# A change to a kernel

A Trainium2 kernel in raw Bass. Each change is traced through the code before it is run; then its result is given, and at the end why.

## The inputs

From the reference program:

~~~python
D_MODEL = 1024
BATCH = 1
SEQ = 2048
DEPTH = 1
CTX_LEN = 256
GRID_W = 64
D_MIX = D_MODEL
HEAD_DIM = 64
D_POOL = D_MIX // 4
D_RWKV = (D_MIX - D_POOL) // 2
D_HGRN = D_MIX - D_POOL - D_RWKV
POOL_WINDOWS = (2, 4, 8, 16)
N_POOL_GROUPS = len(POOL_WINDOWS)
POOL_GROUP = D_POOL // N_POOL_GROUPS
H_RWKV = D_RWKV // HEAD_DIM
H_HGRN = D_HGRN // HEAD_DIM
LORA_W = 64
LORA_A = 64
N_DIR = 2
HGRN_CHUNK = 32
D_RWKV_IN = 3 * D_RWKV + N_DIR * (LORA_W + LORA_A)
D_IN = D_POOL + D_RWKV_IN + 2 * D_HGRN + N_DIR * D_HGRN + D_MIX
ALPHA = float((2 * DEPTH) ** 0.25)
BETA = float((8 * DEPTH) ** -0.25)
LN_EPS = 1e-5
GN_EPS = 64e-5
RMS_EPS = 1e-6
DEPTH_2 = 2
INNER = D_MODEL
A_WIDTH = INNER // 2
B_WIDTH = INNER - A_WIDTH
B_HEADS = B_WIDTH // HEAD_DIM
B_KV_HEADS = B_HEADS // 4
KV_WIDTH = B_KV_HEADS * HEAD_DIM
CONV_WIDTH = 31
Q_BLOCK = 128
ROPE_THETA = 10000.0
C_WIDTH = INNER // 2
C_GROUPS = 4
C_GROUP_DIM = C_WIDTH // C_GROUPS
D_WIDTH = INNER - C_WIDTH
NA_ROWS = 8
def setup_inputs(seed=0):
    out = dict(first_inputs(seed))
    for name, value in second_inputs(seed + 1).items():
        if name != "x":
            out[name + "_2"] = value
    return out
def setup_inputs(seed=0):
    import zlib
    import numpy as np
    out = dict(_drawn_inputs(seed))
    spreads = {}
    factors = {'ctx': 3.826,
     'c_ctx': 3.764,
     'mod_b': 3.835,
     'pool_scale': 4.452,
     'rwkv_w_up': 3.406,
     'rwkv_a0': 8.0,
     'rwkv_gn_g': 7.727,
     'rwkv_gn_b': 8.0,
     'hgrn_norm_g': 7.279,
     'ln_b': 2.872,
     'ctx_2': 4.484,
     'ab_b_ada_2': 8.0,
     'ab_norm_g_2': 8.0,
     'ab_conv_b_2': 8.0,
     'ab_ln_g_2': 8.0,
     'ab_ln_b_2': 8.0,
     'ab_q_norm_g_2': 8.0,
     'ab_k_norm_g_2': 8.0,
     'cd_b_ada_2': 8.0,
     'cd_norm_g_2': 6.981,
     'cd_rpb_2': 8.0}
    for name, (base, spread) in spreads.items():
        noise = np.random.default_rng([zlib.crc32(name.encode()), seed]).standard_normal(out[name].shape)
        drawn = base * np.exp(spread * noise) if base else spread * noise
        out[name] = jnp.asarray(drawn.astype(out[name].dtype))
    for name, factor in factors.items():
        out[name] = (out[name] * factor).astype(out[name].dtype)
    return out
~~~

## The kernel

This version passes the check below. Parts that the changes do not touch are left out, as marked.

~~~python
from contextlib import ExitStack
import numpy as np
import concourse.bass as bass
from concourse import mybir
from concourse.alu_op_type import AluOpType as ALU
F32 = mybir.dt.float32
F32R = mybir.dt.float32r
ACT = mybir.ActivationFunctionType
AX = mybir.AxisListType.X
ds = bass.ds
P = 128
D = 1024
KT = D // P
SEQ = 2048
CTX = 256
T = SEQ + CTX
NT = 512
HD = 64
# ... lines 19 to 26 left out
    def sb(self, name, shape, dt=F32):
        return self.ctx.enter_context(self.nc.sbuf_tensor(f"{self.name}_{name}", list(shape), dt))
    def banks(self, n):
        return [self.ctx.enter_context(self.nc.psum_tensor(f"{self.name}_bank{i}", [P, NT], F32)) for i in range(n)]
    def sem(self, name):
        self.all_sems.append(self.nc.alloc_semaphore(f"{self.name}_{name}"))
        return self.all_sems[-1]
    def sems(self, name, n):
        return [self.sem(f"{name}{i}") for i in range(n)]
class Chain:
    def __init__(self, eng, sem):
        self.eng, self.sem, self.done, self.base, self.n = eng, sem, 0, 0, 0
# ... lines 39 to 48 left out
QUARTERS = [slice(32 * n, 32 * n + 2) for n in range(4)]
# ... lines 50 to 121 left out
def project_rwkv(nc, s, hT, wv, out, chunks_lat, first_part, row0, shift, w0, w_up, a0, a_up, k_k, k_a, r_k, head_ones, seg, R, E, bonusT, saved):
    W = 2 * P
# ... lines 124 to 130 left out
    CHUNKS = chunks_lat + [(SEQ, CTX)]
# ... lines 132 to 143 left out
    w_sb = s.sb("w0", [P, KT, P])
# ... lines 145 to 162 left out
    side = [s.ctx.enter_context(nc.psum_tensor(f"{s.name}_side{x}", [P, NT], F32)) for x in range(3)]
# ... lines 164 to 168 left out
        s.sem(x) for x in ("arrays_ready", "stored", "bon_ready", "bon_full", "bon_sum", "bon_out"))
    def halves(x):
        return x[:].rearrange("p (c t) -> p c t", t=P)
    with nc.Block() as block:
# ... lines 173 to 350 left out
        def _(dve):
            made = [0]
# ... lines 353 to 362 left out
            def taps(i):
                m, cc = ITEMS[i]
                ends = [x for x, there in ((0, cc in (0, SEQ // W)), (W + 1, cc >= SEQ // W - 1)) if there]
# ... lines 366 to 374 left out
                for lot in ((0, 1), (2,) if m else (2, 3, 4)):
# ... lines 376 to 380 left out
                    at = {}
                    for x in range(3):
                        for j in lot:
                            dst, t, src = dsts[j], 3 * j + m if j < 3 else 6 + j, raw[j][:, x:x + W]
# ... lines 385 to 400 left out
            def main(i):
# ... lines 402 to 428 left out
                for d in range(2):
                    dve.wait_ge(exps, 2 * i + d + 1)
                    dve.wait_ge(step, aa)
                    at = HD - 1 if d == 0 else 0
                    ends = arr[d][:, :, 1, :].rearrange("p c (a t) -> p c a t", t=HD)[:, :, :, at]
                    s0 = step_of(d, 2 * cc)
                    dst = e[:, 2 * m + d, s0:s0 + 2, :] if d == 0 else e[:, 2 * m + d, s0 - 1:s0 + 1, :]
# ... lines 436 to 466 left out
def norm_project(nc, name, x_lat, x_ctx, mod, gain, w, out, groups, ident, eps, later=(), conv=None, rwkv=None):
    NLAT, NCTX = SEQ // P, CTX // P
    TILES = [(x_lat, n, 0, n * P) for n in range(NLAT)] + [(x_ctx, n, 1, SEQ + n * P) for n in range(NCTX)]
    N = len(TILES)
# ... lines 471 to 477 stand in the diff
        hT = [s.sb(f"hT_{part}", [P, KT, T], F32R) for part in ("high", "low")]
        COLS = [(m, with_ctx) for m0, count, with_ctx in groups for m in range(m0, m0 + count)]
        if conv:
            COLS[0:8] = [(half * 4 + t, True) for t in range(4) for half in (1, 0)]
        wv = w.rearrange("(k p) n -> p k n", p=P)
        def weight_tiles():
            tiles = [s.sb(f"w{u}", [P, KT, P]) for u in range(2)]
            parts = [[s.sb(f"w{u}_{part}", [P, KT, P], F32R) for part in ("high", "low")] for u in range(2)]
            return tiles, parts, s.sems("w_full", 2), s.sem("w_high"), s.sem("w_split")
        EARLY = 1 if later else 2
        if later:
# ... lines 489 to 491 left out
            w_full, w_high, w_split = s.sems("w0_full", 2), s.sem("w0_high"), s.sem("w0_split")
# ... lines 493 to 497 left out
        if EARLY:
            eo, e_out = [] if later else [s.sb(f"eo{u}", [P, NT]) for u in range(NO)], s.sems("e_out", NO)
# ... lines 500 to 504 left out
        with ExitStack() as ctx1:
            s1 = Scope(nc, ctx1, name + "n")
            if EARLY:
                e_banks = s1.banks(2 * EARLY)
                e_ps = [e_banks[2 * e:2 * e + 2] for e in range(EARLY)]
                e_full, e_free = s1.sems("e_full", EARLY), s1.sems("e_free", EARLY)
            idn = s1.sb("idn", [P, P])
# ... lines 512 to 518 left out
            summed, eps_set, h_part = s1.sem("summed"), s1.sem("eps_set"), s1.sem("h_part")
            ag = [s1.sb(f"ag{u}", [P, 2]) for u in range(2)]
            va = [s1.sb(f"va{u}", [P, 1]) for u in range(2)]
            sd = [s1.sb(f"sd{u}", [P, 1]) for u in range(2)]
            hf = [s1.sb(f"h{u}", [P, KT, P]) for u in range(2)]
            if later:
                w_sb, eo = [hf[0]], [s1.sb("eo", [P, NT])]
            ps = [ctx1.enter_context(nc.psum_tensor(f"{name}n_tr{u}", [P, KT, P], F32)) for u in range(2)]
# ... lines 527 to 538 stand in the diff
            const_in, fac_ready, chain = s1.sem("const_in"), s1.sem("fac_ready"), s1.sem("chain")
            x_full, xn_full = s1.sems("x_full", NX), s1.sem("xn_full")
            var_ready, sd_ready = s1.sem("var_ready"), s1.sem("sd_ready")
            tr_full, h_full = s1.sem("tr_full"), s1.sem("h_full")
            NCONST = 5 if gain is None else 6
            with nc.Block() as block:
                @block.sync
                def _(sp):
                    def load_x(t):
                        src, n, _, _ = TILES[t]
                        if t >= NX:
                            sp.wait_ge(xn_full, t - NX + 1)
# ... lines 551 to 559 stand in the diff
                    load_x(0)
                    for n in range(EARLY):
                        m = COLS[n][0]
                        sp.dma_start(w_sb[n][:], wv[:, :, m * P:(m + 1) * P]).then_inc(w_full[n], 16)
                    sp.dma_start(idn[:], ident).then_inc(const_in, 16)
# ... lines 565 to 573 left out
                    for t in range(1, NX):
                        load_x(t)
                    for t in range(N):
                        if t < len(PIECES):
                            load_piece(t)
# ... lines 579 to 585 stand in the diff
                            sp.wait_ge(w_split, n - 1)
                            m = COLS[n][0]
                            sp.dma_start(w_sb[n % 2][:], wv[:, :, m * P:(m + 1) * P]).then_inc(w_full[n % 2], 16)
                @block.tensor
# ... lines 590 to 602 stand in the diff
                        t0, cnt = CHUNKS[c]
                        if h == 0:
                            pe.wait_ge(w_split, e + 1)
# ... lines 606 to 608 left out
                        for k in range(h * KT // SHARES, (h + 1) * KT // SHARES):
                            mm = split_product(nc, e_ps[e][c % 2][:, 0:cnt], [a[:, k, :] for a in w_part[e]],
                                               [a[:, k, t0:t0 + cnt] for a in hT], k == 0, k == KT - 1)
                        if h == SHARES - 1:
                            mm.then_inc(e_full[e], 1)
# ... lines 614 to 633 left out
                def _(act):
                    def root(t):
# ... lines 636 to 638 left out
                        else:
                            act.wait_ge(x_full[t % NX], (t // NX + 1) * 16)
# ... lines 641 to 644 left out
                            nc.scalar.activation(xn[t % 2][:], x[t % NX][:], ACT.Square, accum_out=va[t % 2][:]).then_inc(summed, 1)
                            act.wait_ge(summed, t + 1)
                            nc.scalar.activation(sd[t % 2][:], va[t % 2][:], ACT.Sqrt, bias=eps_col[:], scale=1.0 / D).then_inc(sd_ready, 1)
                    def load_x(t):
                        src, n, _, _ = TILES[t]
# ... lines 650 to 715 left out
                def _(pool):
# ... lines 717 to 727 left out
                    for t in range(N):
                        to = slice(TILES[t][3], TILES[t][3] + P)
# ... lines 730 to 733 left out
                        split_high(nc.gpsimd, hT[0][:, :, to], hf[t % 2][:]).then_inc(high_ready, 1)
                        pool.wait_ge(high_ready, t + 1)
                        split_low(nc.gpsimd, hT[1][:, :, to], hf[t % 2][:], hT[0][:, :, to]).then_inc(split, 1)
                        if 2 <= t < 2 + len(PIECES):
                            send(t - 2)
                    for u in range(3 if later else 0):
                        pool.wait_ge(mo_out[u], 16 * len(range(u, len(PIECES), 3)))
                @block.vector
                def _(dve):
                    link = Chain(dve, chain)
                    def stats(t):
                        u = t % 2
                        dve.wait_ge(x_full[t % NX], (t // NX + 1) * 16)
# ... lines 747 to 757 left out
                    def normal(t):
# ... lines 759 to 763 left out
                        if gain is None:
                            n = nc.vector.tensor_scalar(xn[u][:], x[t % NX][:], ag[u][:, 0:1], sd[u][:], ALU.subtract, ALU.mult)
                        else:
# ... lines 767 to 773 stand in the diff
                            link(nc.vector.tensor_tensor(rows, mp[q % 2][part, 0:PIECES[q][2]], rows, ALU.add))
                        nc.vector.tensor_tensor(rows, mp[q % 2][QUARTERS[3], 0:PIECES[q][2]], rows, ALU.add).then_inc(mo_full, 1)
                    def early_out(c):
# ... lines 777 to 838 left out
        if conv:
            conv_w, conv_b, conv_out = conv
            K, R, HALF = conv_w.shape[0], conv_w.shape[0] // 2, SEQ // 2
            PARTS = [[(0, HALF, 0, HALF + R, R, 0)], [(HALF, HALF, HALF - R, SEQ, 0, 0), (SEQ, CTX, SEQ, CTX, R, HALF + 2 * R)]]
            SPAN = [HALF, HALF + 2 * R + CTX]
# ... lines 844 to 851 left out
            wt, cb = s.sb("wt", [P, 4, K]), s.sb("cb", [P, 4])
# ... lines 853 to 857 left out
        with nc.Block() as block:
            @block.sync
            def _(sp):
# ... lines 861 to 872 left out
                def keep_taps(i):
                    t, half = GROUPS[i]
                    sp.wait_ge(tap_done, TAPS[i + 1])
                    for t0, n, _, _, _, base in PARTS[half]:
                        at = base
# ... lines 878 to 1016 left out
def out_project(nc, name, yT, zT, w, parts, kind, gain, bias):
# ... lines 1018 to 1020 left out
    with ExitStack() as ctx:
# ... lines 1022 to 1046 left out
        rows = [(gate, gate_r[g]) for g, (_, gate, _, _, _) in enumerate(parts)]
# ... lines 1048 to 1050 left out
        with nc.Block() as block:
# ... lines 1052 to 1133 left out
            def _(dve):
# ... lines 1135 to 1140 left out
                def finish(t):
# ... lines 1142 to 1150 left out
                    dst = o if kind == "plain" else r
# ... lines 1152 to 1187 left out
class Pooling:
    ROWS, W = SEQ // HD, HD
# ... lines 1190 to 1258 left out
MT_R = D_R // P
CH = T // P
# ... lines 1261 to 1266 left out
def rwkv_scan(nc, R, E, masks, levels, eye, ident, YR):
    C = HD
    NG = MT_R
    NU = 2 * NG
    NCX, NLT = CTX // P, SEQ // P
# ... lines 1272 to 1279 stand in the diff
    FIRST_HALF, SECOND_HALF = 3 * NG, 3 * NG + 1
    FRONTS_AT = 3
    with ExitStack() as ctx:
# ... lines 1283 to 1291 stand in the diff
        S = [s.sb(f"S{a}", [P, NG, 2, HD]) for a in range(2)]
        mk = s.sb("mk", [P, 2, 6, C])
        lv = s.sb("lv", [P, LV, 2, 2, P])
        ey = s.sb("ey", [P, P])
        idn = s.sb("idn", [P, P])
        e = s.sb("e", [P, NU, 2 * CH])
        inv = [ctx.enter_context(nc.psum_tensor(f"rsc_inv{x}", [P, 2, NT], F32)) for x in range(2)]
        db = ctx.enter_context(nc.psum_tensor("rsc_db", [P, 2, NT], F32))
# ... lines 1300 to 1308 stand in the diff
        def item(i):
            n, j = divmod(i, NI)
            lev, g = divmod(j, NG)
            return n, lev + 1, g
        def taken(i):
            return i // NI * (NI - NG) + min(i % NI, NI - NG)
        def emitted(n):
            return max(0, n - NCX)
        def front_banks(f):
            return (inv[0], inv[1], db, gram, db, gram)[f] if f < NU else gram
# ... lines 1319 to 1328 stand in the diff
            return flat[:, X_AL * P:X_AL * P + 6 * C].rearrange("p (a t) -> p a t", a=2)[:, :, 0:C]
        with nc.Block() as block:
            @block.sync
            def _(sp):
# ... lines 1333 to 1346 stand in the diff
                    sp.dma_start(dst[:], src).then_inc(const_in, 16)
                for u in range(2, NU):
                    load(0, u)
                for n in range(1, 3):
                    for u in range(NU):
                        load(n, u)
                for n in range(NS):
                    if n + 3 < NS:
                        for u in range(NU):
                            if u % 2 == 0:
                                sp.wait_ge(pq_ready, NG * n + u // 2 + 1)
# ... lines 1358 to 1364 left out
                for b in range(2):
                    sp.wait_ge(y_out[b], 32 * len([n for n in range(NCX, NS) if n % 2 == b]))
            @block.gpsimd
            def _(pool):
# ... lines 1369 to 1390 stand in the diff
                pool.wait_ge(const_in, 16 * 5)
                for n in range(NS):
                    scaled(n, 0)
                    scaled(n, 1)
                    for u in range(NU):
# ... lines 1396 to 1399 left out
            def _(pe):
                def mm(out, l, r, start=True, stop=True):
                    return nc.tensor.matmul(out, l, r, start=start, stop=stop)
                def turned(n, u):
                    f = n * NU + u
                    x, to = X[n % 3][u], front_banks(f)
                    pe.wait_ge(xe_ready, f + 1)
                    if f >= NU:
                        pe.wait_ge(m4_done, f)
# ... lines 1409 to 1428 stand in the diff
                    tk, wt, d = TK[n % 2][g], W[n % 2][g], inv[i % 2]
                    if lev == 1:
                        pe.wait_ge(start_ready, n * NU + 2 * g + 2)
                        pe.wait_ge(tl_done, n * NU + 2 * g + 2)
                    else:
                        pe.wait_ge(w_ready, i - NG + 1)
                    if i >= 2:
                        if item(i - 2)[1] == LV - 1:
                            pe.wait_ge(w_ready, i - 1)
                        else:
# ... lines 1439 to 1465 stand in the diff
                    pe.wait_ge(w_ready, n * NI + NI - NG + g + 1)
                    if g:
                        pe.wait_ge(gy_ready, n * NG + g)
                    elif n:
                        pe.wait_ge(st_ready, 2 * n)
                        if emitted(n):
                            pe.wait_ge(y_ready, 2 * emitted(n))
                    for h in range(2):
# ... lines 1474 to 1505 stand in the diff
                        pe.wait_ge(gy_ready, n * NG + NG)
                        if n:
                            pe.wait_ge(st_ready, 2 * n)
                    else:
                        pe.wait_ge(st_ready, 2 * n + 1)
                    for g in range(NG):
                        for u in range(2):
                            cp = x if u == 0 else 1 - x
                            for q in HEADS:
                                at = g * P + u * HD
                                last = mm(db[q, 0, at:at + HD], PQ[g][q, u, cp, 0, :], S[x][q, g, u, :])
                    last.then_inc(st_full, 1)
# ... lines 1518 to 1521 left out
                    for g in range(NG):
                        for u in range(2):
                            cp = x if u == 0 else 1 - x
                            for q in HEADS:
                                at = g * P + u * HD
                                last = mm(db[q, 1, at:at + HD], S[x][q, g, u, :], PQ[g][q, u, cp, 1, :])
                    last.then_inc(y_full, 1)
# ... lines 1529 to 1535 left out
                for n in range(NS + 1):
                    for j in range(NI):
# ... lines 1538 to 1548 left out
                        if j >= FRONTS_AT and n + 1 < NS:
                            u, part = divmod(j - FRONTS_AT, 2)
                            (turned, grams)[part](n + 1, u)
            @block.scalar
            def _(act):
# ... lines 1554 to 1561 stand in the diff
                    k = 2 if lev == 1 else 1
                    nc.scalar.copy(TK[n % 2][g][:, K_Z:K_Z + k, :, :].rearrange("p a u t -> p u a t"),
# ... lines 1564 to 1570 stand in the diff
                act.wait_ge(const_in, 16 * 5)
                for u in range(NU):
                    turned(0, u)
                for n in range(NS + 1):
                    for j in range(NI):
                        if n < NS:
# ... lines 1577 to 1579 left out
                        if j >= FRONTS_AT and n + 1 < NS and (j - FRONTS_AT) % 2 == 0:
                            turned(n + 1, (j - FRONTS_AT) // 2)
            @block.vector
            def _(dve):
# ... lines 1584 to 1606 stand in the diff
                        src = db[:, :, u * P:(u + 1) * P].rearrange("p c (a t) -> p c a t", a=2)
                        plus = X[n % 3][2 * g + u][:, X_I:X_RH + 1:X_RH - X_I, :].rearrange("p a (c t) -> p c a t", c=2)
                        last = nc.vector.tensor_tensor(PQ[g][:, u, :, :, :], src, plus, ALU.add)
                    last.then_inc(pq_ready, 1)
                def state(n, x):
                    dve.wait_ge(st_full, 2 * n + x + 1)
                    dve.wait_ge(gy_ready, n * NG + NG)
# ... lines 1614 to 1621 left out
                    to = Y[n % 2][:, :, 0::3, :] if x == 0 else Y[n % 2][:, :, 1:3, :]
                    gy = GY[:, :, 1::6, :] if x == 0 else GY[:, :, 5:2:-2, :]
                    nc.vector.tensor_tensor(to, ys, gy, ALU.add).then_inc(y_ready, 1)
# ... lines 1625 to 1638 left out
def hgrn(nc, PT, q0, i0, z0, masks, ident, head_ones, YH):
    LV = 6
    HALF = SEQ // 2
    NLT, NCX = SEQ // P, CTX // P
    HU = HALF // P
    PHASES = [(m, d) for m in range(MT_R) for d in range(2)]
    NP = len(PHASES)
    WALK = [sorted(range(CH), key=lambda c: step_of(d, c)) for d in range(2)]
    NU = NP * CH
    ORDER = ((0, 1), (1, 0))
    LEAD, NK = 3, 5
    PAIRS = LV // 2
    MC = 2 * PAIRS * HD
    REGIONS = (slice(0, HALF), slice(HALF, SEQ), slice(SEQ, T))
    BLOCKS = [T >> (j + 1) for j in range(LV - 1)]
    STARTS = [sum(BLOCKS[:j]) for j in range(LV)]
    with ExitStack() as ctx:
# ... lines 1656 to 1661 left out
        LVL = [s.sb(f"lv{u}", [P, LV, HALF]) for u in range(2)]
        mk, idn = s.sb("mk", [P, 2, MC]), s.sb("idn", [P, P])
        ones = s.sb("ones", [P, P])
        KI = [s.sb(f"KI{u}", [P, 3, P]) for u in range(NK)]
        PR = [s.sb(f"P{u}", [P, 2, MC]) for u in range(2)]
        S = [s.sb(f"S{u}", [P, HD]) for u in range(6)]
        Y = [s.sb(f"Y{u}", [P, HALF]) for u in range(2)]
        sc = [ctx.enter_context(nc.psum_tensor(f"hg_sc{u}", [P, 2, NT], F32)) for u in range(2)]
        yb = ctx.enter_context(nc.psum_tensor("hg_yb", [P, 2, NT], F32))
        tb = [ctx.enter_context(nc.psum_tensor(f"hg_tb{u}", [P, NT], F32)) for u in range(2)]
# ... lines 1672 to 2041 left out
def head_norm(nc, name, items, mean_ones, gather, spread, rope=None, before=None, later=None):
# ... lines 2043 to 2045 left out
        NI, SLOTS, W, NG = len(items), 3, SEQ // 8, 8
# ... lines 2047 to 2049 left out
        for it in items:
# ... lines 2051 to 2059 left out
        inv = [s.sb(f"inv{u}", [P, W]) for u in range(2)]
# ... lines 2061 to 2064 left out
        first = before[0](nc, ctx, *before[1], banks[4:8])
        MC = 384
        PIECES = [c * MC for c in range(4, 3 * D // MC)] if later else []
# ... lines 2068 to 2281 left out
    CHUNKS = [(c * NT, NT) for c in range(4)] + [(SEQ, CTX)]
# ... lines 2283 to 2287 left out
        self.rows = yT[0:self.NTL * P, :].rearrange("(t p) n -> p t n", p=P)
        self.y = [s.sb(f"y{c}", [P, self.NTL, NT]) for c in range(len(self.CHUNKS))]
        self.sq = [s.sb(f"sq{u}", [P, self.NTL, NT]) for u in range(2)]
        self.inv = [s.sb(f"inv{u}", [P, NT]) for u in range(2)]
# ... lines 2292 to 2455 left out
        idn, one = s.sb("idn", [P, P]), s.sb("one", [P, HD])
# ... lines 2457 to 2484 left out
        z_full, o_free, rec_ready, y_ready, y_out = s.sem("z_full"), s.sem("o_free"), s.sem("rec_ready"), s.sem("y_ready"), s.sems("y_out", 2)
# ... lines 2486 to 2964 left out
def neighbours(nc, QKV, rpb, one_hot, ident, yT, row0):
    NH, QT, ROW = 8, SEQ // P, 64
    R, NDC, NDD = 8, 31, 16
# ... lines 2968 to 2974 left out
    with ExitStack() as ctx:
# ... lines 2976 to 2978 left out
        idn = s.sb("idn", [P, P])
        rp = s.sb("rp", [64, NH, NDD])
        raw = s.sb("raw", [P, 64])
        const_in, filled, rp_ready, prod, taken = (s.sem(n) for n in ("const_in", "filled", "rp_ready", "prod", "taken"))
# ... lines 2983 to 2986 left out
        NS = len(STEPS)
# ... lines 2988 to 2999 left out
        ta, tb = (ctx.enter_context(nc.psum_tensor(f"na_t{n}", [P, NT], F32)) for n in "ab")
# ... lines 3001 to 3259 left out
def program(nc, a, out):
# ... lines 3261 to 3265 left out
    R, E = scratch("rwkv_chunks", (CH, MT_R, 2, P, 5, P)), scratch("rwkv_ends", (P, 6, 2 * CH))
# ... lines 3267 to 3269 left out
    later = [(a["c_2"], a["c_ctx_2"], a["ab_w_ada_2"][0], a["ab_b_ada_2"][0], mods[1]),
             (a["c_2"], a["c_ctx_2"], a["cd_w_ada_2"][0], a["cd_b_ada_2"][0], mods[2]),
             (a["c"], a["c_ctx"], a["mod_w"][0], a["mod_b"][0], mods[0])]
# ... lines 3273 to 3277 left out
    items = []
    for m in range(MT_R):
        r = slice(m * P, (m + 1) * P)
        items.append(dict(w=SEQ, a=YR[0, r, :], b=YR[1, r, :], center=1, eps=64e-5, gain=a["rwkv_gn_g"][0, r],
                          bias=a["rwkv_gn_b"][0, r], plus=bonus[r, :], rotate=0, out=y1[(2 + m) * P:(3 + m) * P, 0:SEQ]))
        items.append(dict(w=SEQ, a=YH[r, :], b=None, center=0, eps=1e-6, gain=a["hgrn_norm_g"][0, r],
                          bias=None, plus=None, rotate=0, out=y1[(5 + m) * P:(6 + m) * P, 0:SEQ]))
# ... lines 3285 to 3290 left out
    items, q_gain, k_gain = [], a["ab_q_norm_g_2"][0], a["ab_k_norm_g_2"][0]
# ... lines 3292 to 3308 left out
def constants():
# ... lines 3310 to 3328 left out
    lv = np.zeros((P, 2, 7, P), f)
    for d in range(2):
        for j in range(7):
            b = 2 ** j
            late_t, late_s = t % (2 * b) >= b, s % (2 * b) >= b
            lv[:, d, j] = (s // (2 * b) == t // (2 * b)) & ((late_t & ~late_s) if d == 0 else (~late_t & late_s))
    spots = [[lv[0:HD, :, 2 * i + (x != half), 0:HD] for x in range(2) for i in range(3)] for half in range(2)]
    c["hgrn_masks"] = np.concatenate([np.concatenate(x, 2) for x in spots], 0)
    s, t = np.arange(HD)[:, None], np.arange(HD)[None]
    c["rwkv_masks"], c["rwkv_levels"] = np.zeros((P, 2, 6, HD), f), np.zeros((P, 6, 2, 2, P), f)
# ... lines 3339 to 3345 stand in the diff
    tok = np.arange(SEQ)
    inv = f(10000.0) ** (-np.arange(16, dtype=f) / f(16))
    ang = np.concatenate([(tok // 64).astype(f)[:, None] * inv, (tok % 64).astype(f)[:, None] * inv], -1).astype(f)
    c["rope_cos"], c["rope_sin"] = (np.tile(np.repeat(fn(ang).T, 2, axis=0), (2, 1)).astype(f) for fn in (np.cos, np.sin))
    c["rope_swap"] = np.zeros((P, P), f)
# ... lines 3351 to 3388 left out
~~~

## The check

Each version is built for the chip and then run in the instruction-level simulator with its race detector on. The run must end, and the outputs must be finite and agree with the reference within bounds. A version can fail by a data race, a semaphore race, a deadlock, NaN or inf, wrong values, a read of memory that it has not written, or a refusal by the build. The simulator fills memory that was never written with NaN and refuses most reads of bytes that still belong to an earlier tile.

## Change 1, to the kernel above

~~~diff
--- before.py
+++ after.py
@@ -471,7 +471,8 @@
     MC = 384
     PIECES = [(l, c * MC, MC) for l in range(2) for c in range(3 * D // MC)][:12] if later else []
     PIECES += [(2, c, min(MC, 3 * D - c)) for c in range(2 * D, 3 * D, MC)] if later else []
-    NX = 2 if later else 3
+    NX = 3
+    HK = KT // 2
     CHUNKS = [(c * NT, NT) for c in range(SEQ // NT)] + [(SEQ, CTX)]
     with ExitStack() as ctx:
         s = Scope(nc, ctx, name)
@@ -527,12 +528,12 @@
             if later:
                 cond = xn[1][:, 0:len(later) * 2 * KT].rearrange("p (l r k) -> p l r k", l=len(later), r=2)
                 cond_act = s1.sb("cond_act", [P, len(later), KT, 2])
-                mw = [s1.sb(f"mw{u}", [P, KT, MC]) for u in range(2)]
+                mw = [s1.sb(f"mw{u}", [P, HK, MC]) for u in range(3)]
                 mo = [s1.sb(f"mo{u}", [2, MC]) for u in range(3)]
-                w_next = mw[0][:, :, 0:P]
+                w_next = mw[0][:].rearrange("p k n -> p (k n)")[:, 0:KT * P].rearrange("p (k n) -> p k n", n=P)
                 mp = [ctx1.enter_context(nc.psum_tensor(f"{name}n_mod{u}", [P, NT], F32)) for u in range(2)]
                 cond_in, act_ready = s1.sem("cond_in"), s1.sem("act_ready")
-                mw_full, mo_out, bias_in = s1.sems("mw_full", 2), s1.sems("mo_out", 3), s1.sems("bias_in", 3)
+                mw_full, mo_out, bias_in = s1.sems("mw_full", 3), s1.sems("mo_out", 3), s1.sems("bias_in", 3)
                 mw_free, mo_full = s1.sem("mw_free"), s1.sem("mo_full")
             split, high_ready, pool_turn = s1.sem("split"), s1.sem("high_ready"), s1.sem("pool_turn")
             aggr_turn = s1.sem("aggr_turn")
@@ -551,9 +552,11 @@
                         sp.dma_start(x[t % NX][:], src[n * P:(n + 1) * P, :]).then_inc(x_full[t % NX], 16)
                     def load_piece(q):
                         l, c, n = PIECES[q]
-                        if q >= 2:
-                            sp.wait_ge(mw_free, q - 1)
-                        sp.dma_start(mw[q % 2][:, :, 0:n], later[l][2].rearrange("(p k) n -> p k n", k=KT)[:, :, c:c + n]).then_inc(mw_full[q % 2], 16)
+                        for x in (2 * q, 2 * q + 1):
+                            if x >= 3:
+                                sp.wait_ge(mw_free, x - 2)
+                            rows = later[l][2].rearrange("(p k) n -> p k n", k=KT)[:, x % 2 * HK:(x % 2 + 1) * HK, c:c + n]
+                            sp.dma_start(mw[x % 3][:, :, 0:n], rows).then_inc(mw_full[x % 3], 16)
                         if q >= 3:
                             sp.wait_ge(mo_out[q % 3], q // 3 * 16)
                         sp.dma_start(mo[q % 3][:, 0:n], later[l][3][c:c + n].partition_broadcast(2)).then_inc(bias_in[q % 3], 16)
@@ -579,7 +582,7 @@
                         if not later and t + NX < N:
                             load_x(t + NX)
                         if later and t == len(PIECES) + 1:
-                            sp.wait_ge(mw_free, len(PIECES))
+                            sp.wait_ge(mw_free, 2 * len(PIECES))
                             sp.dma_start(w_next, wv[:, :, NEXT * P:(NEXT + 1) * P]).then_inc(w_full[1], 16)
                         if not later and t in (4, 6):
                             n = EARLY + (t - 4) // 2
@@ -590,13 +593,14 @@
                 def _(pe):
                     def piece(q):
                         l, _, n = PIECES[q]
-                        pe.wait_ge(mw_full[q % 2], (q // 2 + 1) * 16)
                         if q >= 2:
                             pe.wait_ge(mo_full, q - 1)
-                        for k in range(KT):
-                            mm = nc.tensor.matmul(mp[q % 2][QUARTERS[k % 4], 0:n], cond_act[:, l, k, :], mw[q % 2][:, k, 0:n],
-                                                  start=(k < 4), stop=(k >= KT - 4))
-                        mm.then_inc(mw_free, 1)
+                        for x in (2 * q, 2 * q + 1):
+                            pe.wait_ge(mw_full[x % 3], (x // 3 + 1) * 16)
+                            for k in range(HK):
+                                mm = nc.tensor.matmul(mp[q % 2][QUARTERS[k], 0:n], cond_act[:, l, x % 2 * HK + k, :], mw[x % 3][:, k, 0:n],
+                                                      start=(x % 2 == 0), stop=(x % 2 == 1))
+                            mm.then_inc(mw_free, 1)
                     def early(j):
                         u, h = HALVES[j]
                         c, e = UNITS[u]
@@ -767,7 +771,7 @@
                             n = nc.vector.tensor_scalar(xn[u][:], x[t % NX][:], sd[u][:], None, ALU.mult)
                         n.then_inc(xn_full, 1)
                     def biased(q):
-                        dve.wait_ge(mw_free, q + 1)
+                        dve.wait_ge(mw_free, 2 * (q + 1))
                         dve.wait_ge(bias_in[q % 3], (q // 3 + 1) * 16)
                         rows = mo[q % 3][:, 0:PIECES[q][2]]
                         for part in QUARTERS[0:3]:
@@ -1272,8 +1276,9 @@
     NS = NCX + NLT
     LV = 6
     NI = NG * (LV - 1)
-    X_I, X_AL, X_RH, X_BE, X_KA, X_V = range(6)
-    K_AL, K_BE, K_KA, K_V, K_A, K_AR, K_KL, K_KR, K_AT, K_S0, K_Z, K_W0 = range(12)
+    X_I, X_AL, X_RH, X_KB, X_V = 0, 1, 2, 3, 5
+    K_AL, K_E, K_V, K_M, K_AT, K_S0, K_Z, K_W0 = 0, 1, 3, 5, 9, 10, 11, 12
+    K_N = 13
     HEADS = [slice(h * HD, (h + 1) * HD) for h in range(2)]
     CHUNKS = [slice(c * C, (c + 1) * C) for c in range(2)]
     LANES = [(cp, h) for h in range(2) for cp in range(2)]
@@ -1283,9 +1288,9 @@
         s = Scope(nc, ctx, "rsc")
         X = [[s.sb(f"X{b}{u}", [P, 6, P]) for u in range(NU)] for b in range(3)]
         XE = [s.sb(f"XE{b}", [P, 2, P]) for b in range(2)]
-        TK = [[s.sb(f"TK{b}{g}", [P, 12, 2, P]) for g in range(NG)] for b in range(2)]
+        TK = [[s.sb(f"TK{b}{g}", [P, K_N, 2, P]) for g in range(NG)] for b in range(2)]
         W = [[s.sb(f"W{b}{g}", [P, 2, 2, P]) for g in range(NG)] for b in range(2)]
-        X12 = [s.sb(f"X12{g}", [P, 2, 2, 2, HD]) for g in range(NG)]
+        XA = [s.sb(f"XA{g}", [P, 2, 2, HD]) for g in range(NG)]
         PQ = [s.sb(f"PQ{g}", [P, 2, 2, 2, HD]) for g in range(NG)]
         GY = s.sb("GY", [P, NG, 8, HD])
         Y = [s.sb(f"Y{b}", [P, NG, 4, HD]) for b in range(2)]
@@ -1300,9 +1305,9 @@
         gram = ctx.enter_context(nc.psum_tensor("rsc_gram", [P, 2, NT], F32))
         const_in, zeroed = s.sem("const_in"), s.sem("zeroed")
         x_in = [s.sems(f"x_in{b}", NU) for b in range(3)]
-        xe_ready, tl_full, tl_done, gram_full, m4_done, s0_ready, start_ready = (
-            s.sem(n) for n in ("xe_ready", "tl_full", "tl_done", "gram_full", "m4_done", "s0_ready", "start_ready"))
-        z_full, z_taken, n_full, w_half, n_taken, w_ready = (s.sem(n) for n in ("z_full", "z_taken", "n_full", "w_half", "n_taken", "w_ready"))
+        xe_ready, tl_full, tl_done, gram_full, m4_done, start_ready = (
+            s.sem(n) for n in ("xe_ready", "tl_full", "tl_done", "gram_full", "m4_done", "start_ready"))
+        z_full, z_taken, n_full, n_taken, w_ready = (s.sem(n) for n in ("z_full", "z_taken", "n_full", "n_taken", "w_ready"))
         x12_full, x12_ready, pq_full, pq_ready, gy_full, gy_ready = (
             s.sem(n) for n in ("x12_full", "x12_ready", "pq_full", "pq_ready", "gy_full", "gy_ready"))
         st_full, st_ready, y_full, y_ready, y_out = s.sem("st_full"), s.sem("st_ready"), s.sem("y_full"), s.sem("y_ready"), s.sems("y_out", 2)
@@ -1319,10 +1324,14 @@
         def other(t):
             return slice(C, P) if t.start == 0 else slice(0, C)
         def rows_of(u, t):
-            return t if u == 0 else other(t)
+            return other(t) if u == 0 else t
+        def pair(tk, rows, h, u, a, b, v=0):
+            both = tk[rows, :, :, :].rearrange("p a u (h t) -> p (a u h) t", h=2)
+            x, y = 4 * a + 2 * u + h, 4 * b + 2 * (1 - u if v else u) + h
+            return both[:, x:y + 1:y - x, :]
         def alpha_rho(x, h, u, cp):
             flat = x[HEADS[h], :, :].rearrange("p a t -> p (a t)")
-            if u % 2 == 0:
+            if u % 2:
                 return x[HEADS[h], X_AL:X_RH + 1, CHUNKS[cp]]
             if cp == 0:
                 return flat[:, X_AL * P + C:X_AL * P + 3 * C].rearrange("p (a t) -> p a t", a=2)
@@ -1333,14 +1342,20 @@
                 def load(n, u):
                     m, d = divmod(u, 2)
                     x, b = X[n % 3][u], n % 3
-                    if d == 0:
-                        c = NLT + n if n < NCX else n - NCX
-                        sp.dma_start(x[:, X_AL:, :], R[c, m, d]).then_inc(x_in[b][u], 16)
-                        return
-                    src = R[NS - 1 - n, m, d] if n < NCX else R[NLT - 1 - (n - NCX), m, d]
-                    sp.dma_start(x[:, X_RH:, :], src[:, 1:, :]).then_inc(x_in[b][u], 16)
-                    for t in CHUNKS:
-                        sp.dma_start(x[:, X_AL, other(t)], src[:, 0, t]).then_inc(x_in[b][u], 16)
+                    if n < NCX:
+                        src = R[NS - 1 - n if d else NLT + n, m, d]
+                    else:
+                        src = R[NLT - 1 - (n - NCX) if d else n - NCX, m, d]
+                    if d:
+                        sp.dma_start(x[:, X_AL:X_RH + 1, :], src[:, 0:2, :]).then_inc(x_in[b][u], 16)
+                    else:
+                        sp.dma_start(x[:, X_RH, :], src[:, 1, :]).then_inc(x_in[b][u], 16)
+                        for t in CHUNKS:
+                            sp.dma_start(x[:, X_AL, other(t)], src[:, 0, t]).then_inc(x_in[b][u], 16)
+                    keys = x[:, X_KB:X_KB + 2, :].rearrange("p a (c t) -> p (a c) t", c=2)
+                    sp.dma_start(keys[:, 1:3, :], src[:, 2, :].rearrange("p (c t) -> p c t", c=2)).then_inc(x_in[b][u], 16)
+                    sp.dma_start(keys[:, 0:4:3, :], src[:, 3, :].rearrange("p (c t) -> p c t", c=2)).then_inc(x_in[b][u], 16)
+                    sp.dma_start(x[:, X_V, :], src[:, 4, :]).then_inc(x_in[b][u], 16)
                 for u in range(2):
                     load(0, u)
                 for dst, src in ((e, E), (ey, eye), (idn, ident), (mk, masks), (lv, levels)):
@@ -1369,22 +1384,17 @@
                 def scaled(n, u):
                     f = n * NU + u
                     x = X[n % 3][u]
-                    pool.wait_ge(x_in[n % 3][u], (n // 3 + 1) * (16 if u % 2 == 0 else 48))
+                    pool.wait_ge(x_in[n % 3][u], (n // 3 + 1) * (96 if u % 2 == 0 else 64))
                     if f >= 2:
                         pool.wait_ge(tl_full, f - 1)
                     ends = e[:, u, 2 * n:2 * n + 2]
                     nc.gpsimd.tensor_tensor(x[:, X_I, :].rearrange("p (c t) -> p c t", c=2), ey[:].rearrange("p (c t) -> p c t", c=2),
                                             ends.unsqueeze(2).broadcast_to([P, 2, C]), ALU.mult)
-                    nc.gpsimd.tensor_tensor(XE[u % 2][:].rearrange("p a (c t) -> p a c t", c=2),
-                                            x[:, X_BE:X_KA + 1, :].rearrange("p a (c t) -> p a c t", c=2),
-                                            ends.unsqueeze(1).unsqueeze(3).broadcast_to([P, 2, 2, C]), ALU.mult).then_inc(xe_ready, 1)
+                    nc.gpsimd.tensor_tensor(XE[u % 2][:], x[:, X_KB:X_KB + 2, :], ends.unsqueeze(2).broadcast_to([P, 2, P]), ALU.mult).then_inc(xe_ready, 1)
                 def start_of(n, u):
                     g, d = u // 2, u % 2
                     pool.wait_ge(m4_done, n * NU + u + 1)
                     tk = TK[n % 2][g]
-                    if d == 0:
-                        nc.gpsimd.tensor_tensor(tk[:, K_S0, d, :], tk[:, K_A, d, :], lv[:, 0, d, 0, :], ALU.mult).then_inc(s0_ready, 1)
-                        pool.wait_ge(s0_ready, n * NG + g + 1)
                     nc.gpsimd.tensor_tensor(W[n % 2][g][:, d, :, :], tk[:, K_S0:K_AT - 1:-1, d, :], ey[:].unsqueeze(1).broadcast_to([P, 2, P]),
                                             ALU.add).then_inc(start_ready, 1)
                 nc.gpsimd.memset(S[0][:], 0.0).then_inc(zeroed, 1)
@@ -1409,20 +1419,21 @@
                     elif f >= 4:
                         pe.wait_ge(m4_done, f - 1)
                     for j, src in enumerate((x[:, X_AL, :], XE[u % 2][:, 0, :], XE[u % 2][:, 1, :], x[:, X_V, :])):
-                        for cp, h in LANES:
-                            t = mm(to[CHUNKS[cp], h, j * C:(j + 1) * C], src[HEADS[h], CHUNKS[cp]], idn[HEADS[h], HEADS[h]])
+                        t = nc.tensor.transpose(to[:, 0, j * P:(j + 1) * P], src, idn[:])
                     t.then_inc(tl_full, 1)
                 def grams(n, u):
                     f = n * NU + u
                     x, to = X[n % 3][u], front_banks(f)
                     pe.wait_ge(tl_done, f + 1)
-                    for a, at in ((X_BE, 0), (X_KA, 2 * C)):
-                        for cp, h in LANES:
-                            mm(to[CHUNKS[cp], h, at:at + 2 * C], x[HEADS[h], a, CHUNKS[cp]], alpha_rho(x, h, u, cp))
+                    for cp in range(2):
+                        for h in range(2):
+                            mm(to[:, h, cp * P:(cp + 1) * P], x[HEADS[h], X_KB + cp, :], alpha_rho(x, h, u, cp))
                     for cp, h in LANES:
-                        last = mm(to[CHUNKS[cp], h, 4 * C:5 * C], x[HEADS[h], X_AL, rows_of(u % 2, CHUNKS[cp])], x[HEADS[h], X_BE, CHUNKS[cp]])
-                    for cp, h in LANES if u % 2 else ():
-                        last = mm(to[rows_of(u % 2, CHUNKS[cp]), h, 5 * C:6 * C], x[HEADS[h], X_BE, CHUNKS[cp]], x[HEADS[h], X_AL, rows_of(u % 2, CHUNKS[cp])])
+                        be = slice(C, P) if cp == 0 else slice(0, C)
+                        mm(to[other(CHUNKS[cp]), h, 4 * C:5 * C], x[HEADS[h], X_AL, rows_of(u % 2, CHUNKS[cp])], x[HEADS[h], X_KB + cp, be])
+                    for cp, h in LANES:
+                        be, al = slice(C, P) if cp == 0 else slice(0, C), rows_of(u % 2, CHUNKS[cp])
+                        last = mm(to[al, h, 5 * C:6 * C], x[HEADS[h], X_KB + cp, be], x[HEADS[h], X_AL, al])
                     last.then_inc(gram_full, 1)
                 def asked(i):
                     n, lev, g = item(i)
@@ -1439,27 +1450,24 @@
                             pe.wait_ge(n_taken, taken(i - 1))
                     for h in range(2):
                         for u in range(2):
-                            for t in CHUNKS:
-                                last = mm(d[rows_of(u, t), u, HEADS[h]], tk[t, K_A, u, HEADS[h]], wt[t, u, 1, HEADS[h]])
+                            for cp, t in enumerate(CHUNKS):
+                                z = other(t)
+                                last = mm(d[rows_of(u, t), u, HEADS[h]], tk[z, K_M + 2 * cp, u, HEADS[h]], wt[z, u, 1, HEADS[h]])
                     if lev == 1:
                         for h in range(2):
                             for u in range(2):
-                                for t in CHUNKS:
-                                    last = mm(d[rows_of(u, t), u, P + h * HD:P + (h + 1) * HD], tk[t, K_KL, u, HEADS[h]], tk[t, K_V, u, HEADS[h]])
+                                for cp, t in enumerate(CHUNKS):
+                                    last = mm(d[rows_of(u, t), 1 - u, P + h * HD:P + (h + 1) * HD], tk[t, K_M + 2 * cp, u, HEADS[h]], tk[t, K_V + cp, u, HEADS[h]])
                     last.then_inc(z_full, 1)
                 def grown(i):
                     n, lev, g = item(i)
-                    tk, wt, flat = TK[n % 2][g], W[n % 2][g], inv[i % 2][:].rearrange("p b t -> p (b t)")
+                    tk, wt, d = TK[n % 2][g], W[n % 2][g], inv[i % 2]
                     pe.wait_ge(z_taken, i + 1)
                     for h in range(2):
-                        if lev < LV - 1:
-                            for t in CHUNKS:
-                                at = 5 * P + h * HD
-                                mm(flat[t, at:at + HD], wt[other(t), 1, 0, HEADS[h]], tk[other(t), K_Z, 1, HEADS[h]])
                         for u in range(2):
                             for z in CHUNKS:
-                                at = 3 * P * u + h * HD
-                                last = mm(flat[z, at:at + HD], tk[z, K_Z, u, HEADS[h]], wt[z, u, 0, HEADS[h]])
+                                at = u * P + h * HD
+                                last = mm(d[z, 0, at:at + HD], tk[z, K_Z, u, HEADS[h]], wt[z, u, 0, HEADS[h]])
                     last.then_inc(n_full, 1)
                 def solved(n, g):
                     tk, wt = TK[n % 2][g], W[n % 2][g]
@@ -1474,32 +1482,24 @@
                         for u in range(2):
                             for t in CHUNKS:
                                 z = rows_of(u, t)
-                                last = mm(db[t, u, h * P:(h + 1) * P], wt[z, u, 0, HEADS[h]], tk[z, K_AL:K_W0 + 1:K_W0 - K_AL, u, HEADS[h]])
+                                last = mm(db[other(t), u, h * P:(h + 1) * P], wt[z, u, 0, HEADS[h]], pair(tk, z, h, u, K_AL, K_W0, 1))
                     last.then_inc(x12_full, 1)
                 def moves(n, g):
-                    tk, x12 = TK[n % 2][g], X12[g]
+                    tk = TK[n % 2][g]
                     pe.wait_ge(x12_ready, n * NG + g + 1)
                     for u in range(2):
                         for cp, h in LANES:
-                            t = CHUNKS[cp]
-                            last = mm(db[HEADS[h], cp, u * P:(u + 1) * P], x12[t, u, h, 0, :], tk[t, K_BE:K_AR + 1:K_AR - K_BE, u, HEADS[h]])
+                            z = other(CHUNKS[cp])
+                            last = mm(db[HEADS[h], cp, u * P:(u + 1) * P], XA[g][z, u, h, :], pair(tk, z, h, u, K_E + cp, K_M + 1 + 2 * cp))
                     last.then_inc(pq_full, 1)
                 def gains(n, g):
-                    tk, x12 = TK[n % 2][g], X12[g]
+                    tk = TK[n % 2][g]
                     pe.wait_ge(pq_ready, n * NG + g + 1)
                     for u in range(2):
                         for cp, h in LANES:
-                            t = CHUNKS[cp]
-                            mm(db[HEADS[h], cp, u * P:u * P + HD], tk[t, K_KA, u, HEADS[h]], tk[t, K_V, u, HEADS[h]], stop=False)
+                            mm(db[HEADS[h], cp, u * P:u * P + HD], tk[:, K_E + cp, u, HEADS[h]], tk[:, K_V + cp, u, HEADS[h]])
                         for cp, h in LANES:
-                            t = CHUNKS[cp]
-                            mm(db[HEADS[h], cp, u * P:u * P + HD], tk[t, K_BE, u, HEADS[h]], x12[t, u, h, 1, :], start=False)
-                        for cp, h in LANES:
-                            t = CHUNKS[cp]
-                            mm(db[HEADS[h], cp, u * P + HD:(u + 1) * P], tk[t, K_V, u, HEADS[h]], tk[t, K_KR, u, HEADS[h]], stop=False)
-                        for cp, h in LANES:
-                            t = CHUNKS[cp]
-                            last = mm(db[HEADS[h], cp, u * P + HD:(u + 1) * P], x12[t, u, h, 1, :], tk[t, K_AR, u, HEADS[h]], start=False)
+                            last = mm(db[HEADS[h], cp, u * P + HD:(u + 1) * P], tk[:, K_V + cp, u, HEADS[h]], tk[:, K_M + 1 + 2 * cp, u, HEADS[h]])
                     last.then_inc(gy_full, 1)
                 def state(n, x):
                     if x == 0:
@@ -1554,8 +1554,9 @@
                 def turned(n, u):
                     f = n * NU + u
                     act.wait_ge(tl_full, f + 1)
-                    nc.scalar.copy(TK[n % 2][u // 2][:, K_AL:K_V + 1, u % 2, :].rearrange("p a (h t) -> p h a t", h=2),
-                                   front_banks(f)[:, :, 0:4 * C].rearrange("p h (a t) -> p h a t", a=4)).then_inc(tl_done, 1)
+                    tk, to = TK[n % 2][u // 2], front_banks(f)[:, 0, :].rearrange("p (a t) -> p a t", a=4)
+                    nc.scalar.copy(tk[:, K_AL:K_V + 1, u % 2, :], to)
+                    nc.scalar.copy(tk[CHUNKS[1], K_V + 1, u % 2, :], to[CHUNKS[1], 3, :]).then_inc(tl_done, 1)
                 def asked(i):
                     n, lev, g = item(i)
                     act.wait_ge(z_full, i + 1)
@@ -1564,7 +1565,12 @@
                                    inv[i % 2][:, :, 0:k * P].rearrange("p u (a t) -> p u a t", a=k)).then_inc(z_taken, 1)
                 def solved(n, g):
                     act.wait_ge(x12_full, n * NG + g + 1)
-                    nc.scalar.mul(X12[g][:].rearrange("p u h a k -> p u (h a k)"), db[:, :, 0:2 * P], -1.0).then_inc(x12_ready, 1)
+                    made = db[:, :, 0:2 * P].rearrange("p u (h a k) -> p u h a k", h=2, a=2)
+                    nc.scalar.mul(XA[g][:], made[:, :, :, 0, :], -1.0)
+                    for cp, t in enumerate(CHUNKS):
+                        z = other(t)
+                        last = nc.scalar.mul(TK[n % 2][g][z, K_V + cp, :, :].rearrange("p u (h k) -> p u h k", h=2), made[z, :, :, 1, :], -1.0)
+                    last.then_inc(x12_ready, 1)
                 def gains(n, g):
                     act.wait_ge(gy_full, n * NG + g + 1)
                     nc.scalar.copy(GY[:, g, :, :].rearrange("p (c x) k -> p c (x k)", c=2), db[:, :, 0:2 * P]).then_inc(gy_ready, 1)
@@ -1584,23 +1590,24 @@
                 def grams(n, u):
                     f = n * NU + u
                     dve.wait_ge(gram_full, f + 1)
-                    items = 5 + u % 2
-                    dst = TK[n % 2][u // 2][:, K_A:K_A + items, u % 2, :].rearrange("p a (h t) -> p h a t", h=2)
-                    src = front_banks(f)[:, :, 0:items * C].rearrange("p h (a t) -> p h a t", a=items)
-                    nc.vector.tensor_tensor(dst, src, mk[:, u % 2, 0:items, :].unsqueeze(1).broadcast_to([P, 2, items, C]), ALU.mult).then_inc(m4_done, 1)
+                    dst = TK[n % 2][u // 2][:, K_M:K_M + 6, u % 2, :].rearrange("p a (h t) -> p h a t", h=2)
+                    src = front_banks(f)[:, :, 0:6 * C].rearrange("p h (a t) -> p h a t", a=6)
+                    nc.vector.tensor_tensor(dst, src, mk[:, u % 2, :, :].unsqueeze(1).broadcast_to([P, 2, 6, C]), ALU.mult).then_inc(m4_done, 1)
                 def grown(i):
                     n, lev, g = item(i)
                     dve.wait_ge(n_full, i + 1)
-                    w0 = W[n % 2][g][:].rearrange("p u w t -> p (u w) t")
-                    new = inv[i % 2][:].rearrange("p b t -> p (b t)")[:, 0:6 * P].rearrange("p (n t) -> p n t", t=P)
-                    made_of = lv[:, lev, :, :, :].rearrange("p u w t -> p (u w) t").bitcast(mybir.dt.uint32)
+                    wt = W[n % 2][g]
+                    new = inv[i % 2][:, 0, 0:2 * P].rearrange("p (u t) -> p u t", u=2)
+                    made = nc.vector.copy_predicated(wt[:, :, 0, :], lv[:, lev, :, 0, :].bitcast(mybir.dt.uint32), new)
                     if lev == LV - 1:
-                        nc.vector.copy_predicated(w0[:, 0::2, :], made_of[:, 0::2, :], new[:, 0::3, :]).then_inc(w_ready, 1)
-                    else:
-                        nc.vector.copy_predicated(w0[:, 0, :], made_of[:, 0, :], new[:, 0, :]).then_inc(w_half, 1)
-                        nc.vector.copy_predicated(w0[:, 2:4, :], made_of[:, 2:4, :], new[:, 3::2, :]).then_inc(n_taken, 1)
-                        dve.wait_ge(w_half, taken(i + 1))
-                        nc.vector.transpose(w0[:, 1, :], w0[:, 0, :]).then_inc(w_ready, 1)
+                        made.then_inc(w_ready, 1)
+                        return
+                    made.then_inc(n_taken, 1)
+                    dve.wait_ge(n_taken, taken(i + 1))
+                    nc.vector.transpose(wt[:, 0, 1, :], wt[:, 0, 0, :])
+                    for t in CHUNKS:
+                        last = nc.vector.transpose(wt[other(t), 1, 1, :], wt[t, 1, 0, :])
+                    last.then_inc(w_ready, 1)
                 def moves(n, g):
                     dve.wait_ge(pq_full, n * NG + g + 1)
                     for u in range(2):
@@ -3339,7 +3346,9 @@
     for d in range(2):
         strict, incl = (s < t, s <= t) if d == 0 else (s > t, s >= t)
         small = lv[0:HD, d, 0:6, 0:HD].copy()
-        c["rwkv_masks"][:, d] = np.tile(np.stack([-1.0 * strict, incl, strict, incl, -small[:, 0].T, -small[:, 0]], 1), (2, 1, 1))
+        first, last = -small[:, 0].T, -small[:, 0]
+        c["rwkv_masks"][0:HD, d] = np.stack([strict, incl, -1.0 * strict, incl, first, last], 1)
+        c["rwkv_masks"][HD:P, d] = np.stack([-1.0 * strict, incl, strict, incl, first, last], 1)
         for way, x in enumerate((small, small.transpose(2, 1, 0))):
             c["rwkv_levels"][:, :, d, way] = np.tile(x, (2, 1, 2))
     c["eye_64"] = np.tile(np.eye(HD, dtype=f), (2, 2))
~~~

### Trace

1. Hunks in order.
- `norm_project`: `NX = 3` always; `HK = 4`.
- `mw`: three `[P, 4, 384]` tiles; `w_next` a flat view of `mw[0]`; three `mw_full`.
- `load_piece`: two half loads x = 2q, 2q+1 into `mw[x % 3]`.
- `w_next` load waits `mw_free >= 2 * len(PIECES)`.
- PE `piece`: two halves into `mp[q % 2]`.
- `biased` waits `mw_free >= 2(q+1)`.
- `rwkv_scan`: new X and TK indices; `K_N = 13`; `XA` replaces `X12`; `s0_ready`, `w_half` removed.
- `rows_of` and `alpha_rho` parity swapped; `pair` added.
- `load`: more DMAs on `x_in`; `scaled`, `start_of` follow.
- PE `turned` (transposes), `grams`, `asked`, `grown`, `solved`, `moves`, `gains` rewritten.
- ACT `turned`, `solved`; DVE `grams`, `grown`; `rwkv_masks`.

2. `mw` ring. PIECES = 12 + 3 = 15, so x = 0..29. Load x = 3 into `mw[0]` waits `mw_free >= 1`, raised by half 0's last matmul; x = 29 (slot 2) waits 27, half 26. The Trainium skill (PSUM — Partial Sum Buffer) states that matmuls complete in program order, so that increment covers all four. `mw_full[x % 3]` has one DMA in flight; x = 29 waits 160. `w_next` uses 1024 of 1536 elements, after `mw_free >= 30`. Quarter k sums K-slices k and 4+k, with start on the first half, as `k < 4` did. Closed.

3. Space. `mw` goes from 24576 to 18432 bytes and `x` gains 4096, so `norm_project` shrinks. TK grows 6 × 1024 bytes and XA saves 3 × 1024. With `NX = 3` the waits use `t % NX`; the ACT call site of `load_x` is left out.

4. Does `x_in` match? d = 0 issues RH, two AL halves, two key DMAs and V: 6 × 16 = 96. d = 1 issues 4 × 16 = 64. `scaled` waits those totals per round. `keys` is [ka0 | be0 | be1 | ka1], so row `X_KB + cp` holds chunk cp only, and `ends` broadcasts over that row axis correctly. The keys destination steps stay within a partition.

5. ACT `turned`. The transposes fill bank 0 (4 × 128 fp32). The first copy writes TK rows 0..3, the second row 4 on partitions 64..127: disjoint. Row 3 keeps V chunk 0 on 0..63, row 4 holds V chunk 1 on 64..127. ACT `solved` fills row 3 on 64..127 and row 4 on 0..63 before `gains` reads all 128 partitions, through `x12_ready`, `pq_full`, `pq_ready`. Was the overwritten part of row 3 needed? `asked` reads `tk[t, K_V + cp]`, chunk 1 from row 4, so no. Only the last instruction of each ACT function signals; ScalarE's queue is strict FIFO, and the waits follow the last writer.

6. Layout. Gram column block cp has partitions [ka; be] for cp 0 and [be; ka] for cp 1. The masks match: +strict on the ka half, −strict on the be half. So A of chunk t lives on `other(t)`, and `tk[z, K_M + 2 * cp]` with `z = other(t)` reads A; `tk[t, K_M + 2 * cp]` reads KL. AT is written on `other(CHUNKS[cp])`; S0 on `al`. With X_AL swapped for u = 0, `rows_of(0, t) = other(t)` names its columns. For u = 0, W way 0 and way 1 share partitions (plain transpose); for u = 1 way 0 is on t and way 1 on `other(t)`, which the two cross transposes produce. `alpha_rho` for u = 0, cp = 0 gives AL[64:128] then RH[0:64], both chunk 0. The removed `s0_ready` goes with a removed pool write; DVE `grams` now writes `K_S0` (rows 5..10) under `m4_done`, which `start_of` waits on.

7. `pair` and `K_W0`. KL·V lands in `d[.., 1 - u, P:]`, is copied to `tk[K_W0, 1 - u]`, and `pair(..., K_AL, K_W0, 1)` reads index 48 + 2(1−u) + h of 52: the same slot, on partitions `rows_of(u, t)`. Written before read.

8. Does the block-wise DVE transpose serve u = 1? The Trainium skill (VectorE: DVE Perf Modes) gives it 32×32 blocks only. The old code used it for u = 0 below the last level, where the inverse is diagonal in 32-blocks after level 4; the same structure holds for u = 1. The transposes read `wt[.., 0, :]` after `dve.wait_ge(n_taken, taken(i + 1))`: i = 0 waits 1; i = 11 waits 12; i = 15 waits `taken(16)` = 13, the thirteenth increment. Input starts at partition 0 and output at 64, both 64 wide; the Trainium skill does not say this is refused. PE reuse of `inv` waits on `n_taken`, now raised by the only PSUM reader. PE `asked` reads way 1 after `w_ready`, on the last transpose; earlier PE reads of way 1 precede `n_full`.

9. Do two row tiles write one bank? The Trainium skill (PSUM — Partial Sum Buffer) says different row tiles must not access one bank at once; the measured collision is per bank × quadrant.
- `asked`, first loop: for u = 0, row tile z writes partitions z of bank 0; for u = 1, row tile z writes `other(z)` of bank 1. Each bank-half has one row tile.
- Second loop: u = 0, row t writes `other(t)` of bank 0's partner, bank 1, agreeing with row z → `other(z)` there. u = 1, row t writes t in bank 0, agreeing too. The `1 - u` keeps the pairing.
- `grown`: row z writes z in bank 0 for both u.
- `solved`: u = 0, row `other(t)` writes `other(t)`; u = 1, row t writes `other(t)` in bank 1. One row tile per bank-half.
- `moves`: bank cp takes row `other(CHUNKS[cp])` only.
- `grams`: bank h takes row `HEADS[h]`; its bank 0 follows the full-array transposes after `tl_done`.
- `gains`: full 128 rows, after `pq_ready`.
No conflict appears.

10. Accumulation. Every `mm` is now start and stop, so cleared bits harm nothing. `gains` contracts [ka·e; be·e] with [V; −X2] for cp 0 and [be·e; ka·e] with [−X2; V] for cp 1, the old two-term sums; KR/AR rows pair likewise. Grams writes columns 0..383 on all partitions, which DVE reads. ACT `solved` reads all of `db[:, :, 0:256]`, all written. XA reuse at the next n follows PE `moves` through `x12_full`.

11. Write-after-read on TK row 4: `turned(n + 2)` overwrites rows that `gains(n)` read; its `tl_full` comes from PE transposes issued later, and rows 0..3 had that same ordering. The loop placement lines are partly left out.

12. No printed line yields a certain fault. The riskiest new accesses are the cross-partition `nc.vector.transpose(wt[other(t), 1, 1, :], wt[t, 1, 0, :])`, ordered by the `n_taken` wait but open to a build refusal, and the extra in-flight DMAs on `x_in`, closed by the full-total wait. The unseen ACT `load_x` call under `NX = 3` is a lesser risk. The forecast is a pass.

Verdict before the run: it passes the check (chance of passing: 66 in 100).

### Result

The version passed the check. It also gave the right result on a Trainium2 chip.

## Why change 1 passed

A near version failed with a data race:

~~~text
RaceCondition: Serialization hazard (Pool instruction with Q7 core 4 reading SBUF partitions 64-79 then Pool instruction with Q7 core 0 reading SBUF partitions 64-79): the earlier instruction is Pool instruction #220 and engine Pool is only synchronized with Pool instructions through #217 when the current instruction issues; two Q7 cores both reading, or both writing, the same 16 SBUF partitions at the same time can corrupt data and hang the Pool engine (seen on trn2 hardware). Make the Pool engine wait for the earlier instruction's completion before it issues the current one.
Earlier instruction:
[cut]
~~~

From that version to this one (the hunks that bear on the fault; 3 others are left out):

~~~diff
--- before.py
+++ after.py
@@ -1396,8 +1396,4 @@
                     pool.wait_ge(m4_done, n * NU + u + 1)
                     tk = TK[n % 2][g]
-                    for cp, t in enumerate(CHUNKS):
-                        last = nc.gpsimd.tensor_tensor(tk[rows_of(d, t), K_S0, d, :], tk[other(t), K_M + 2 * cp, d, :], lv[other(t), 0, d, 0, :], ALU.mult)
-                    last.then_inc(s0_ready, 1)
-                    pool.wait_ge(s0_ready, n * NU + u + 1)
                     nc.gpsimd.tensor_tensor(W[n % 2][g][:, d, :, :], tk[:, K_S0:K_AT - 1:-1, d, :], ey[:].unsqueeze(1).broadcast_to([P, 2, P]),
                                             ALU.add).then_inc(start_ready, 1)
@@ -1435,5 +1431,8 @@
                     for cp, h in LANES:
                         be = slice(C, P) if cp == 0 else slice(0, C)
-                        last = mm(to[other(CHUNKS[cp]), h, 4 * C:5 * C], x[HEADS[h], X_AL, rows_of(u % 2, CHUNKS[cp])], x[HEADS[h], X_KB + cp, be])
+                        mm(to[other(CHUNKS[cp]), h, 4 * C:5 * C], x[HEADS[h], X_AL, rows_of(u % 2, CHUNKS[cp])], x[HEADS[h], X_KB + cp, be])
+                    for cp, h in LANES:
+                        be, al = slice(C, P) if cp == 0 else slice(0, C), rows_of(u % 2, CHUNKS[cp])
+                        last = mm(to[al, h, 5 * C:6 * C], x[HEADS[h], X_KB + cp, be], x[HEADS[h], X_AL, al])
                     last.then_inc(gram_full, 1)
                 def asked(i):
@@ -1592,7 +1591,7 @@
                     f = n * NU + u
                     dve.wait_ge(gram_full, f + 1)
-                    dst = TK[n % 2][u // 2][:, K_M:K_M + 5, u % 2, :].rearrange("p a (h t) -> p h a t", h=2)
-                    src = front_banks(f)[:, :, 0:5 * C].rearrange("p h (a t) -> p h a t", a=5)
-                    nc.vector.tensor_tensor(dst, src, mk[:, u % 2, :, :].unsqueeze(1).broadcast_to([P, 2, 5, C]), ALU.mult).then_inc(m4_done, 1)
+                    dst = TK[n % 2][u // 2][:, K_M:K_M + 6, u % 2, :].rearrange("p a (h t) -> p h a t", h=2)
+                    src = front_banks(f)[:, :, 0:6 * C].rearrange("p h (a t) -> p h a t", a=6)
+                    nc.vector.tensor_tensor(dst, src, mk[:, u % 2, :, :].unsqueeze(1).broadcast_to([P, 2, 6, C]), ALU.mult).then_inc(m4_done, 1)
                 def grown(i):
                     n, lev, g = item(i)
~~~

The weakest place is how `K_S0` gets filled. With the new layout A lives on `other(t)`, so building S0 from it needs operands on half the partitions.

The near version did that on Pool, reading `tk[other(t), K_M + 2 * cp, d, :]`. For cp = 0 that operand starts at partition 64. The deciding rule is the message's: Q7 cores count from the operand's start partition, and two cores must not read the same 16 partitions unordered. Core 0 then reads 64-79, which core 4 reads in a 128-partition instruction. The Trainium skill (GPSIMD Engine Reference) adds that consecutive Pool instructions are no barrier between cores.

The wait in front was `m4_done`, raised by DVE, and `s0_ready` was waited on only after both half products. Pool was synchronized through #217, not #220. The later instruction is the cp = 0 product, the only printed Pool read that starts at partition 64; #220 is likely a full-width `tensor_tensor` of `scaled` or the previous `W` add.

The passing version drops that loop. PE writes S0 with `mm(to[al, h, 5 * C:6 * C], ...)`, and DVE masks it into `K_M:K_M + 6` before `m4_done`. The Pool instructions printed for `rwkv_scan` all start at partition 0, so each core keeps its own 16 partitions. The near version on a chip: not run.

The trace in hindsight. Step 6 came closest: it traced S0 to PE and DVE `grams` under `m4_done`. No step checked the start partitions of the remaining Pool operands, which is what separates this version from the failing one.

Step 8 is false in "the only PSUM reader": ACT `asked` also copies from `inv[i % 2]`; `pe.wait_ge(z_taken, i + 1)` in `grown` covers that read.

Steps 3 and 11 rested on left-out lines, and step 5 on queue order for the unsignalled ACT writes. The build and the right result on a chip settle the doubts about the cross-partition `nc.vector.transpose` and the unseen `load_x` call under `NX = 3`.

To carry over. When a layout change moves data between partition halves, check the start partition of every Pool compute operand. One that starts at 64 next to a 128-partition Pool operand, both read or both written, puts two Q7 cores on the same 16 partitions unless Pool waits for the earlier instruction to complete.
